# A change to a kernel

A Trainium2 kernel in raw Bass. Each change is traced through the code before it is run; then its result is given, and at the end why.

## The inputs

From the reference program:

~~~python
D_MODEL = 1024
BATCH = 1
SEQ = 256
DEPTH = 2
DEC_BATCH = 8
DEC_SEQ = 4
PAST_LEN = 2048
PAGE_SIZE = 128
N_MIXERS = 2
N_GLA_LAYERS = (DEPTH + 1) // 2
N_MLSTM_LAYERS = DEPTH // 2
N_DENSE_LAYERS = (DEPTH + 1) // 2
N_MOE_LAYERS = DEPTH // 2
QK_W = D_MODEL // 2
V_W = D_MODEL
GLA_HEADS = 4
GLA_DK = QK_W // GLA_HEADS
GLA_DV = V_W // GLA_HEADS
GLA_RANK = 16
GLA_TAU = 16.0
GLA_IN = 2 * QK_W + 2 * V_W + GLA_RANK
MLSTM_HEADS = 8
MLSTM_DK = QK_W // MLSTM_HEADS
MLSTM_DV = V_W // MLSTM_HEADS
GATE_CAP = 15.0
FORGET_BIAS = 3.0
MLSTM_IN = 2 * QK_W + 2 * V_W + 2 * MLSTM_HEADS
CHUNK = 64
D_FF = 2816
N_EXPERTS = 8
TOP_K = 2
D_FF_EXPERT = 3584
EPS = 1e-6
F32 = jnp.float32
kernel_name = 'gla_mlstm_hybrid_moe_decode_step'
~~~

The reference program's inputs, by name, type and shape:

~~~text
x_prompt: float32 [1, 256, 1024]
x_sample: float32 [8, 4, 1024]
state_gla_S: float32 [1, 8, 4, 128, 256]
state_mlstm_C: float32 [1, 8, 8, 64, 128]
state_mlstm_n: float32 [1, 8, 8, 64]
state_mlstm_m: float32 [1, 8, 8]
norm_mix: float32 [2, 1024]
norm_ffn: float32 [2, 1024]
norm_final: float32 [1024]
gla_w_in: float32 [1, 1024, 3088]
gla_w_a2: float32 [1, 16, 512]
gla_b_a: float32 [1, 512]
gla_g_norm: float32 [1, 4, 256]
gla_w_out: float32 [1, 1024, 1024]
mlstm_w_in: float32 [1, 1024, 3088]
mlstm_b_gate: float32 [1, 16]
mlstm_g_norm: float32 [1, 8, 128]
mlstm_w_out: float32 [1, 1024, 1024]
ffn_w_gu: float32 [1, 1024, 5632]
ffn_w_down: float32 [1, 2816, 1024]
moe_w_router: float32 [1, 1024, 8]
moe_b_router: float32 [1, 8]
moe_w_gu: float32 [1, 8, 1024, 7168]
moe_w_down: float32 [1, 8, 3584, 1024]
~~~

## The kernel

This version passes the check below. Parts that the changes do not touch are left out, as marked.

~~~python
from contextlib import ExitStack
import concourse.bass as bass
from concourse import mybir
F32 = mybir.dt.float32
F32R = mybir.dt.float32r
I32 = mybir.dt.int32
U32 = mybir.dt.uint32
ALU = mybir.AluOpType
ACT = mybir.ActivationFunctionType
AX_X = mybir.AxisListType.X
P = 128
D = 1024
KT = D // P
NP_, NB, NS = 256, 8, 4
NSM = NB * NS
T = NP_ + NSM
L = 128
NC = NP_ // L
TT = 3
TS = [(0, P), (P, P), (NP_, NSM)]
QK = 512
GH, GDV = 4, 256
MH, MDV = 8, 128
# ... lines 24 to 29 left out
CAP = 96
MORE = 5
ITEMS = NE + MORE + 1
SLOT = 2048
# ... lines 34 to 47 left out
WIDE = 512
STEPS = FE // WIDE
HALF = KT // 2
PER = 6 * STEPS
# ... lines 52 to 57 stand in the diff
        uses[name] = (bank, turns[bank])
        turns[bank] += 1
# ... lines 60 to 62 left out
    for layer in range(2):
# ... lines 64 to 109 left out
        else:
# ... lines 111 to 115 left out
            for hf in range(2):
# ... lines 117 to 123 stand in the diff
            use(l + f"up{c}b", 7)
# ... lines 125 to 127 left out
        use(l + "o2", 4)
# ... lines 129 to 150 stand in the diff
                base = 0 if (f % 2 == 0) else 4
# ... lines 152 to 171 left out
def trunk_kernel(nc, ins, outs):
    uses, static_turns = bank_plan()
    (y_p, y_s, S_p, C_p, n_p, m_p, S_s, C_s, n_s, m_s) = outs
    h_rows = nc.dram_tensor("h_rows", [ROWS, D], F32, kind="Internal").ap()
    x_rows = nc.dram_tensor("x_rows", [ROWS, D], F32, kind="Internal").ap()
    with ExitStack() as ctx:
        def sb(name, shape, dt=F32):
            return ctx.enter_context(nc.sbuf_tensor(name, shape, dt))
        def sem(name):
            return ctx.enter_context(nc.semaphore(name))
# ... lines 182 to 189 left out
        psum = [ctx.enter_context(nc.psum_tensor(f"bank{b}", [P, 512], F32)) for b in range(8)]
        ident = sb("ident", [P, P])
        ones = sb("ones", [P, P])
        before = sb("before", [P, P])
        causal = sb("causal", [P, P])
        causal_s = sb("causal_s", [NSM, NSM])
        batch_of = sb("batch_of", [3 * NSM, NB])
# ... lines 197 to 219 left out
        eb = sb("eb", [P, 4, NC + NB])
# ... lines 221 to 224 left out
        m_chunk = sb("m_chunk", [MH, 3, NC + NB])
# ... lines 226 to 229 left out
        n_turned = par_rows[0:4 * (NB + 1), :]
# ... lines 231 to 255 left out
        with nc.sbuf_tensor("work_split", [P, WORK], F32R) as work_split_mem:
            work_split = work_split_mem
        def area(at, *dims, rows_=P, of=None):
            n = 1
            for d in dims:
                n *= d
            v = (work if of is None else of)[0:rows_, at:at + n]
            if len(dims) == 2:
                v = v.rearrange("p (a b) -> p a b", a=dims[0])
            if len(dims) == 3:
                v = v.rearrange("p (a b c) -> p a b c", a=dims[0], b=dims[1])
            return v
# ... lines 268 to 271 left out
        kend = area(3456, 4, T)
# ... lines 273 to 296 stand in the diff
        S0 = area(16000, 2, GH, GDV)
# ... lines 298 to 305 left out
        num = area(0, MH, T)
        sq1 = area(4608, MH, T)
        mh_hi = area(12288, KT, T, of=work_split)
        mh_lo = area(14592, KT, T, of=work_split)
        mw_hi = [area(at, SLOT, of=work_split) for at in (16896, 18944, 20992)]
        mw_hi1 = [area(at, SLOT, of=work_split) for at in (8960, 16896, 18944, 20992, 16896, 18944, 20992, 16896)]
        cand_v = area(24112, 2 * TT + 1, 2, NE)
# ... lines 313 to 322 stand in the diff
        ffg = area(6336, 2, T)
# ... lines 324 to 326 left out
        def es(name, shape, dt=F32):
            return expert_mem.enter_context(nc.sbuf_tensor(name, shape, dt))
# ... lines 329 to 334 left out
        for n, a in enumerate((aT_hi, aT_lo)):
            at = 3 * WIDE + n * 4 * CAP
# ... lines 337 to 359 left out
        p_zero = sem("p_zero")
        qz_zero = sem("qz_zero")
        slot_loaded = [sem(f"slot_loaded{s}") for s in range(RING)]
        fhi_ready = sem("fhi_ready")
        flo_ready = sem("flo_ready")
# ... lines 365 to 381 left out
        osq_added = sem("osq_added")
# ... lines 383 to 390 left out
        qg_ready = sem("qg_ready")
# ... lines 392 to 397 stand in the diff
        v3hi_ready = sem("v3hi_ready")
# ... lines 399 to 406 stand in the diff
# ... lines 407 to 427 left out
        norm_ready = sem("norm_ready")
        n_new_ready = sem("n_new_ready")
        prompt_S_stored = sem("prompt_S_stored")
# ... lines 431 to 435 left out
        g_loaded = sem("g_loaded")
# ... lines 437 to 470 left out
# ... lines 471 to 477 stand in the diff
            return ring[:, s * SLOT:(s + 1) * SLOT], s
# ... lines 479 to 483 left out
        def full(name):
            b, k = uses[name]
            return bank_full[b], k + 1
        def copied(name):
            b, k = uses[name]
            return bank_free[b], k + 1
# ... lines 490 to 644 left out
        def _(gp):
# ... lines 646 to 695 left out
# ... lines 696 to 723 stand in the diff
                    n = (KT - 1) * (i - 1) + kt
                    gp.tensor_tensor(hT[:, 0, :], hT[:, 0, :], hT[:, kt, :], ALU.add).then_inc(sq_added, 1)
# ... lines 726 to 731 stand in the diff
                for a in range(2):
                    gp.dma_start(Cs[b][64 * a:64 * a + 64], by_half(ins["state_mlstm_C"][0, b], a))\
                        .then_inc(S_loaded[b], 16)
            gp.wait_ge(*full("Fw7"))
# ... lines 736 to 738 left out
# ... lines 739 to 768 stand in the diff
# ... lines 769 to 828 left out
        def _(pe):
            taken = [0]
            def begin(name):
                b, k = uses[name]
                if k:
                    pe.wait_ge(bank_free[b], k)
                return psum[b]
            def end(mm, name):
                mm.then_inc(bank_full[uses[name][0]], 1)
# ... lines 838 to 856 left out
            def norm(i, name):
                bk = begin(name)
                for kt in range(KT):
                    pe.wait_ge(sq_ready, KT * i + kt + 1)
                    mm = pe.matmul(bk[:, 0:T], ones[:, :], hT[:, kt, :], start=(kt == 0), stop=(kt == KT - 1))
                end(mm, name)
                normed[0] = i // 2
# ... lines 864 to 993 left out
                qk_tile("L0", "q", m)
# ... lines 995 to 998 left out
            qk_tile("L0", "k", 0)
# ... lines 1000 to 1004 left out
                qk_tile("L0", "k", m)
# ... lines 1006 to 1021 left out
                    r_tile("L0", 0)
# ... lines 1023 to 1026 left out
            def norm_row(l, h):
                bk = begin(f"{l}nb{h}")
                end(pe.matmul(bk[:, 0:T], head_row[:, h, :], row_parts[:, :], start=True, stop=True), f"{l}nb{h}")
            def update(l, c):
                for half, x in enumerate("ab"):
                    name = f"{l}up{c}{x}"
                    bk = begin(name)
                    for h in range(2):
                        g = 2 * half + h
# ... lines 1036 to 1051 stand in the diff
                    bk = begin(name)
                    for m in range(per):
                        g = per * half + m
                        mm = pe.matmul(bk[:, m * n:(m + 1) * n], v_tok[0:n, tt, g * P:(g + 1) * P], scores(g),
# ... lines 1056 to 1061 stand in the diff
                for half, x in enumerate("ab"):
# ... lines 1063 to 1069 left out
                pe.wait_ge(*copied(f"L0kt{tt}"))
# ... lines 1071 to 1077 stand in the diff
            own_part(1, P, lambda g: P0[:, 1, g // 2, :], ["L0o1a", "L0o1b"])
# ... lines 1079 to 1117 stand in the diff
            for c in range(FBLK):
# ... lines 1119 to 1148 left out
            qk_tile("L1", "q", 0)
            norm_of_sum(2, "L1ss")
            for m in range(1, 4):
                qk_tile("L1", "q", m)
# ... lines 1153 to 1160 left out
                qk_tile("L1", "k", m)
# ... lines 1162 to 1225 left out
            r_tile("L1", 0)
# ... lines 1227 to 1238 left out
            r_tile("L1", 1)
# ... lines 1240 to 1255 left out
            r_tile("L1", 2)
# ... lines 1257 to 1267 left out
            r_tile("L1", 3)
            def own_samples():
                pe.wait_ge(*copied("L1sc2"))
                own_part(2, NSM, lambda g: P1s[:, g, :], ["L1o2"])
                den_own(2, NP_, NSM, P1s)
                pe.wait_ge(norm_ready, NC + 1)
                for g in range(MH):
                    mm = pe.matmul(den[0:MH, NP_:T], head_col[:, g, :], qn[:, g, :], start=False, stop=True, skip_group_check=True)
                end(mm, "L1den")
# ... lines 1277 to 1282 stand in the diff
            inter = begin("L1in0")
# ... lines 1284 to 1315 stand in the diff
                    token_tile(kt)
# ... lines 1317 to 1322 left out
            for s in range(TT):
                n = TT - s
                mm = pe.matmul(bk[:, (s + 1) * NE:(TT + 1) * NE].rearrange("p (a e) -> p a e", a=n), ones[:, :],
                               chosen[:, s, :].unsqueeze(1).broadcast_to([P, n, NE]), start=False, stop=(s == TT - 1),
                               skip_group_check=True)
# ... lines 1328 to 1442 left out
        def _(ac):
# ... lines 1444 to 1448 left out
            def take(name):
                b, k = uses[name]
                ac.wait_ge(bank_full[b], k + 1)
                return psum[b]
            def free(ins_, name):
                ins_.then_inc(bank_free[uses[name][0]], 1)
# ... lines 1455 to 1460 left out
            def norm(i, name, source, readers, dst, late=1, between=(), inside={}):
# ... lines 1462 to 1478 left out
            def first_bits(g, n):
                raw, hi, _ = split_parts(g, n)
                i = PART_AT[g] + n
# ... lines 1482 to 1487 stand in the diff
                i = GATE_AT[l] + n
                ac.wait_ge(slot_loaded[i % EARLY_RING], 16 * (i // EARLY_RING + 1))
                if n >= 2:
                    ac.wait_ge(*full(f"L{l}r{2 * n - 3}"))
                ac.activation(hi, raw, ACT.Copy).then_inc(gatehi_ready, 1)
            def normed_hi(l, kts):
                for kt in kts:
                    ac.wait_ge(h_ready, KT * l + kt + 1)
                    ac.activation(th_hi[kt], hT[:, kt, :], ACT.Copy).then_inc(thi_ready, 1)
            def out_bits(l, n):
# ... lines 1498 to 1507 stand in the diff
            def gated_hi(l, o, tiles_):
                for g in tiles_:
                    ac.wait_ge(*copied(f"L{l}nb{g if l else g // 2}"))
                    ac.activation(o_hi[l][:, g, :], o[:, g, :], ACT.Copy).then_inc(ohi_ready, 1)
# ... lines 1512 to 1514 left out
            def values(l, after):
                for s in range(D // COLS):
# ... lines 1517 to 1521 left out
                    ac.activation(v_tok[0:NSM, 2, cols], bk[0:NSM, 0:COLS], ACT.Copy)
                    ac.activation(v3[:, cols], bk[0:STACK, 0:COLS], ACT.Copy).then_inc(v3hi_ready, 1)
# ... lines 1524 to 1534 stand in the diff
                if tt < 2:
                    for half, x in enumerate("ab"):
# ... lines 1537 to 1580 left out
            ac.activation(eb[:, :, NC:NC + NB], cum[:, :, NP_ + NS - 1:T:NS], ACT.Exp, bias=zero, scale=1 / TAU).then_inc(dec_ready, 1)
            ac.wait_ge(qg_ready, 1)
            ac.activation(t1[:, :, :], cum[:, :, :], ACT.Exp, bias=zero, scale=-1 / TAU).then_inc(dec_ready, 1)
            first_bits(0, 6)
            def prepare_gates(l, s):
                if s < 2:
                    normed_hi(l, range(4 * s, 4 * s + 4))
                if s in (1, 2):
                    gate_bits(l, s - 1)
            values("L0", lambda s: prepare_gates(0, s))
# ... lines 1591 to 1632 stand in the diff
# ... lines 1633 to 1665 left out
            ac.activation(k3_1[:, :], kz[0:STACK, NC, :], ACT.Copy).then_inc(k3hi_ready, 1)
# ... lines 1667 to 1670 left out
# ... lines 1671 to 1700 stand in the diff
            out_bits(1, 1)
# ... lines 1702 to 1793 left out
        def _(ve):
# ... lines 1795 to 1799 left out
            def take(name):
                b, k = uses[name]
                ve.wait_ge(bank_full[b], k + 1)
                return psum[b]
            def free(ins_, name):
                ins_.then_inc(bank_free[uses[name][0]], 1)
# ... lines 1806 to 1808 left out
            def stt(out, a, s, b, op0, op1):
                return ve.scalar_tensor_tensor(out=out, in0=a, scalar=s, in1=b, op0=op0, op1=op1)
# ... lines 1811 to 1822 left out
            def norm(i, name):
                free(ve.tensor_scalar(rbc[:, 0, :], take(name)[:, 0:T], 1.0 / D, EPS, ALU.mult, ALU.add), name)
                ve.wait_ge(inv_ready, i + 1)
                polish(rbc[:, 0, :], rbc[:, 1, :], rbc[:, 0, :],
                       lambda ins_: ins_.then_inc(rbc_ready, 1))
                ve.wait_ge(rbc_ready, i + 1)
# ... lines 1829 to 1858 left out
            def gate_lo(l, n):
                raw, hi, lo = gate_parts(l, n)
                ve.wait_ge(gatehi_ready, 4 * l + n + 1)
                ve.tensor_tensor(lo, raw, hi.bitcast(F32), ALU.subtract).then_inc(gatelo_ready, 1)
# ... lines 1863 to 1867 left out
            def out_lo(l, n):
                raw, hi, lo = out_parts(l, n)
                ve.wait_ge(outhi_ready, D // COLS * l + n + 1)
                ve.tensor_tensor(lo, raw, hi.bitcast(F32), ALU.subtract).then_inc(outlo_ready, 1)
# ... lines 1872 to 1951 left out
            value_tile("L0", 0)
            value_tile("L0", 1)
# ... lines 1954 to 1960 left out
            value_tile("L0", 2)
            ve.wait_ge(dec_ready, 5)
            ve.tensor_tensor(k0[:, :, :], k0[:, :, :], t1[:, :, :], ALU.mult).then_inc(qg_ready, 1)
            value_tile("L0", 3)
            values_lo("L0", 0, 0)
            mixer_lo(0, N_QKV - 1)
            value_tile("L0", 4)
            normed_lo(0, range(0, 4))
            values_lo("L0", 0, 1)
            value_tile("L0", 5)
            normed_lo(0, range(4, KT))
            gate_lo(0, 0)
            value_tile("L0", 6)
            values_lo("L0", 0, 2)
            value_tile("L0", 7)
# ... lines 1976 to 1986 left out
                    free(ve.tensor_tensor(P0s, bk, over_heads(causal_s[:, :], GH), ALU.mult), "L0sc2")
# ... lines 1988 to 1991 left out
            for c in range(NC):
# ... lines 1993 to 2003 left out
                if c == 0:
                    ve.wait_ge(*full("L0sc2"))
# ... lines 2006 to 2025 stand in the diff
            step(ve.tensor_tensor(rows[:, 2, :], rows[:, 2, :], rows[:, 1, :], ALU.mult))
            stt(row_parts[0:MH, :], rows[:, 2, :], 1.5, rows[:, 1, :], ALU.add, ALU.mult)
            step(stt(rows[:, 0, :], rows[:, 2, :], 1.5, rows[:, 1, :], ALU.add, ALU.mult))
# ... lines 2029 to 2034 stand in the diff
# ... lines 2035 to 2039 left out
            for m in range(KT):
# ... lines 2041 to 2052 stand in the diff
                for f in (f0, f0 + 1):
# ... lines 2054 to 2109 left out
            def both(out, x, y, op):
                for t0, t1_, c0, n in ((0, NP_, 0, NC), (NP_, T, NC, NB)):
                    w = (t1_ - t0) // n
                    ins_ = ve.tensor_tensor(rows[:, out, t0:t1_].rearrange("p (c t) -> p c t", c=n),
# ... lines 2114 to 2139 left out
                value_tile("L1", m)
            values_lo("L1", D // COLS, 0)
            mixer_lo(2, N_QKV - 1)
            value_tile("L1", 3)
            value_tile("L1", 4)
            normed_lo(1, range(0, 4))
            values_lo("L1", D // COLS, 1)
            value_tile("L1", 5)
# ... lines 2148 to 2163 left out
                    value_tile("L1", 6)
                    gate_lo(1, 0)
            values_lo("L1", D // COLS, 2)
            value_tile("L1", 7)
# ... lines 2168 to 2228 left out
            def add_memory(C, bk, half):
                v = bk[:, :].rearrange("p (j a v) -> p j a v", j=2, a=2)
                for a in range(2):
                    r = slice(64 * a, 64 * a + 64)
                    o = C[r, 2 * half:2 * half + 2, :]
                    ins_ = ve.tensor_tensor(o, o, v[r, :, a, :], ALU.add)
                return ins_
            for c in range(NC):
# ... lines 2237 to 2247 left out
                ve.tensor_tensor(n_cols[:, (c + 1) % 2].rearrange("p (j a) m -> p j a m", a=2),
                                 head_col[:, :, :].rearrange("p (j a) m -> p j a m", a=2),
                                 n_st[(c + 1) % 2].unsqueeze(2).unsqueeze(3).broadcast_to([P, 4, 2, MH]), ALU.mult)\
# ... lines 2251 to 2269 stand in the diff
                    ve.memset(slot_gate[:, :], 0.0).then_inc(pad_zero, 1)
                    step(ve.memset(lg[:, :, :], 0.0))
                    step(ve.memset(chosen[:, :, :], 0.0))
# ... lines 2273 to 2285 stand in the diff
                cols = slice(kt * P, (kt + 1) * P)
                ve.tensor_tensor(h_tok[:, 0:2, cols], x_acc[:, 0:2, cols], g_ffn[:, cols].unsqueeze(1).broadcast_to([P, 2, P]), ALU.mult)
                ve.tensor_tensor(h_tok[0:NSM, 2, cols], x_acc[0:NSM, 2, cols], g_ffn[0:NSM, cols], ALU.mult).then_inc(hg_ready, 1)
# ... lines 2289 to 2291 left out
            ve.wait_ge(g_loaded, 16)
# ... lines 2293 to 2454 left out
    arrays, ins, outs = {}, {}, []
# ... lines 2456 to 2458 left out
        ins[name] = nc.dram_tensor(f"in_{name}_dram", a.shape, _mybir.dt.from_np(a.dtype), kind="ExternalInput").ap()
# ... lines 2460 to 2464 left out
~~~

## The check

Each version is built for the chip and then run in the instruction-level simulator with its race detector on. The run must end, and the outputs must be finite and agree with the reference within bounds. A version can fail by a data race, a semaphore race, a deadlock, NaN or inf, wrong values, a read of memory that it has not written, or a refusal by the build. The simulator fills memory that was never written with NaN and refuses most reads of bytes that still belong to an earlier tile.

## Change 1, to the kernel above

~~~diff
--- before.py
+++ after.py
@@ -52,6 +52,8 @@
 WORK = 24576
 STACK = 3 * NSM
 BIG = 1024.0
+S_TURN = (6, 7, 0, 1, 2, 5, 3, 4)
+S_FIRST = 6
 def bank_plan():
     uses, turns = {}, [0] * 8
     def use(name, bank):
@@ -117,7 +119,7 @@
                 use(f"L1sc1{hf}", 3 + hf)
             use("L1db2", 5)
             use("L1sc2", 3)
-        for m in range(4):
+        for m in range(2 if layer == 0 else 4):
             pj(f"r{m}")
         for c in range(NC):
             use(l + f"up{c}a", 6)
@@ -129,22 +131,37 @@
         if layer == 1:
             use("L1den", 3)
             use("L1nt", 5)
-        use(l + "in0", 0)
         if layer == 0:
-            use(l + "in1", 1)
-        for b in range(NB):
-            pair = (6, 7) if b % 2 == 0 else (2, 3) if layer == 0 else (1, 2)
-            use(l + f"us{b}a", pair[0])
-            use(l + f"us{b}b", pair[1])
-        use(l + "r4", 0)
-        use(l + "ns", 5)
-        use(l + "r5", 1)
-        for h in range(GH if layer == 0 else MH):
-            use(l + f"nb{h}", (2, 0, 1)[h % 3])
-        use(l + "r6", 6)
-        use(l + "r7", 7)
-        for m in range(8):
-            use(l + f"w{m}", 3 + m % 5)
+            use("L0r2", 1)
+            use("L0in0", 0)
+            for p in range(NB):
+                for x, bank in zip("ab", ((6, 7), (2, 3))[p % 2]):
+                    use(f"L0us{p}{x}", bank)
+            use("L0r3", 1)
+            use("L0r4", 0)
+            use("L0ns", 5)
+            use("L0r5", 1)
+            use("L0r6", 4)
+            for h, bank in enumerate((0, 1, 0, 4)):
+                if h == 2:
+                    use("L0r7", 5)
+                use(f"L0nb{h}", bank)
+            for m, bank in enumerate((1, 5, 0, 4, 2, 3, 6, 7)):
+                use(f"L0w{m}", bank)
+        else:
+            use("L1in0", 0)
+            for p in range(NB):
+                use(f"L1us{p}", (6, 7, 1, 2)[p % 4])
+            use("L1r4", 0)
+            use("L1r5", 3)
+            use("L1ns", 5)
+            use("L1r6", 6)
+            for h in range(MH):
+                if h == 3:
+                    use("L1r7", 7)
+                use(f"L1nb{h}", (0, 5, 3)[h % 3])
+            for m in range(8):
+                use(f"L1w{m}", 3 + m % 5)
         if layer == 0:
             use("Fss", 3)
             for f in range(FFT):
@@ -273,24 +290,26 @@
         t1 = area(4608, 4, T)
         t2 = area(5760, 4, T)
         o0 = area(4608, 8, T)
-        sq0 = area(2304, 8, T)
+        sq0 = area(0, 8, T)
         gate_r = area(6912, 8, T)
         v_tok = area(9216, TT, D)
         kz = area(12288, NC + 1, QK)
         v3 = area(23552, D, rows_=STACK, of=work_split)
-        kb = area(9216, 2, QK, rows_=STACK, of=work_split)
+        v3_all = area(23552, D, of=work_split)
+        kb = area(9216, 2, QK, of=work_split)
+        kb1 = area(9216, 2, 2 * QK, of=work_split)
         k3_0 = area(3456, QK, rows_=STACK, of=work_split)
         qm0_mem = area(1152, NB * (GH * NSM + NS))
         qm0 = qm0_mem[:, 0:NB * GH * NSM].rearrange("p (b h t) -> p b h t", b=NB, h=GH)
         vT = [area(6912 + (NP_ + STACK) * n, NP_ + STACK) for n in range(4)]
         kx = area(8448, 4, STACK)
         rowx = area(8832, 2, STACK, rows_=MH)
-        o_tok0 = area(2304, D, rows_=NSM)
+        o_tok0 = area(2304, GDV)
         Ss = [area(at, GH, GDV) for at in (18048, 19072, 20096, 21120, 22144, 13824, 14848, 17024)]
         k3_1 = area(22528, QK, rows_=STACK, of=work_split)
         qm1_mem = area(4608, NB * (MH * NSM + NS))
         qm1 = qm1_mem[:, 0:NB * MH * NSM].rearrange("p (b g t) -> p b g t", b=NB, g=MH)
-        o_tok1 = area(10240, 4 * MDV, rows_=2 * NSM)
+        o_tok1 = area(12288, 2 * MDV)
         Cs = [area(18176 + 512 * b, 4, MDV) for b in range(NB)]
         P0 = area(14848, 2, GH, P)
         P0s = area(14848 + 1024, GH, NSM, rows_=NSM)
@@ -313,10 +332,10 @@
         picked = area(23552, 2 * TT + 1, MORE, 2 * NE)
         squares = area(6912, TT, D)
         g_ffn = area(23552, D)
-        out_hi = [[area(at, SLOT, of=work_split) for at in spots] for spots in ((10240, 20992, 18944, 16896), (14592, 12544, 10496, 20736))]
+        out_hi = [[area(at, SLOT, of=work_split) for at in spots] for spots in ((10240, 16896, 18944, 6912), (14592, 12544, 10496, 20736))]
         o_hi = [area(at, KT, T, of=work_split) for at in (0, 2304)]
         o_lo = [area(at, KT, T, of=work_split) for at in (2304, 4608)]
-        fw_hi = [area(at, SLOT, of=work_split) for at in (6912, 8960, 16896)]
+        fw_hi = [area(at, SLOT, of=work_split) for at in (8960, 16896, 6912)]
         ffa_hi = area(0, FFT, T, of=work_split)
         ffa_lo = [area(11296 + T * f if f < 3 else 18944 + T * (f - 3), T, of=work_split) for f in range(FFT)]
         h_hi, h_lo = mh_hi, mh_lo
@@ -392,6 +411,7 @@
         kend_ready = sem("kend_ready")
         S_loaded = [sem(f"S_loaded{b}") for b in range(NB)]
         S_stored = sem("S_stored")
+        S_last = sem("S_last")
         kb_ready = sem("kb_ready")
         kx_ready = sem("kx_ready")
         rowx_stacked = sem("rowx_stacked")
@@ -399,8 +419,7 @@
         k3hi_ready = sem("k3hi_ready")
         k3_ready = sem("k3_ready")
         qm_ready = sem("qm_ready")
-        inter_read = sem("inter_read")
-        C_scaled = sem("C_scaled")
+        own_done = sem("own_done")
         osq_ready = sem("osq_ready")
         mean_ready = sem("mean_ready")
         rowx_ready = sem("rowx_ready")
@@ -471,7 +490,7 @@
         N_CONST = 42
         N_FIRST = 5
         N_SMALL = 16 * 20
-        S_DONE = 16 * NB
+        S_DONE = 16 * S_FIRST
         C_DONE = S_DONE + 32 * NB
         def slot(i):
             s = i % EARLY_RING
@@ -696,28 +715,44 @@
             def load_S(b):
                 gp.dma_start(Ss[b], ins["state_gla_S"][0, b].rearrange("h k v -> k h v")).then_inc(S_loaded[b], 16)
             gp.wait_ge(*full("L0vt7"))
+            gp.memset(v3_all[STACK:P, :].bitcast(F32), 0.0).then_inc(p_zero, 1)
+            gp.wait_ge(p_zero, 1)
             gp.memset(P0[L // 2:P, :, :, 0:L // 2], 0.0).then_inc(p_zero, 1)
             for b in range(6):
                 load_S(b)
             gp.wait_ge(*full("L0o1b"))
             load_S(6)
+            gp.wait_ge(p_zero, 2)
+            gp.memset(kb[STACK:P, :, :].bitcast(F32), 0.0).then_inc(p_zero, 1)
+            gp.wait_ge(p_zero, 3)
             gp.wait_ge(*copied(f"L0up{NC - 1}a"))
             gp.wait_ge(*copied(f"L0up{NC - 1}b"))
             load_S(7)
             gp.dma_start(S_p[0, 0].rearrange("h k v -> k h v"), S0[:, 0]).then_inc(prompt_S_stored, 16)
-            for b in range(NB):
-                gp.wait_ge(*copied(f"L0us{b}a"))
-                gp.wait_ge(*copied(f"L0us{b}b"))
-                gp.dma_start(S_s[0, b].rearrange("h k v -> k h v"), Ss[b]).then_inc(S_stored, 16)
-            for h in range(GH):
-                gp.wait_ge(osq_ready, h + 1)
-                gp.tensor_tensor(sq0[:, 2 * h, :], sq0[:, 2 * h, :], sq0[:, 2 * h + 1, :], ALU.add).then_inc(osq_added, 1)
+            def store_S(p):
+                gp.wait_ge(*copied(f"L0us{p}a"))
+                gp.wait_ge(*copied(f"L0us{p}b"))
+                gp.dma_start(S_s[0, S_TURN[p]].rearrange("h k v -> k h v"), Ss[S_TURN[p]])\
+                    .then_inc(S_stored if p < S_FIRST else S_last, 16)
             def gate_outputs(l, o, tiles_):
                 for g in tiles_:
                     gp.wait_ge(*copied(f"L{l}r{g}"))
                     gp.wait_ge(osq_ready, (GH + g if l else g // 2) + 1)
                     gp.tensor_tensor(gate_r[:, g, :], gate_r[:, g, :], o[:, g, :], ALU.mult).then_inc(og_ready, 1)
-            gate_outputs(0, o0, range(KT))
+            store_S(0)
+            store_S(1)
+            for h in range(GH):
+                gp.wait_ge(osq_ready, h + 1)
+                gp.tensor_tensor(sq0[:, 2 * h, :], sq0[:, 2 * h, :], sq0[:, 2 * h + 1, :], ALU.add).then_inc(osq_added, 1)
+            gate_outputs(0, o0, range(3))
+            store_S(2)
+            store_S(3)
+            gate_outputs(0, o0, (3,))
+            store_S(4)
+            store_S(5)
+            gate_outputs(0, o0, range(4, KT))
+            store_S(6)
+            store_S(7)
             def add_squares(i):
                 for kt in range(1, KT):
                     gp.wait_ge(sq_ready, KT * i + kt + 1)
@@ -726,6 +761,7 @@
                     gp.wait_ge(sq_added, n)
             add_squares(1)
             gp.wait_ge(S_stored, S_DONE)
+            gp.wait_ge(S_last, 16 * (NB - S_FIRST))
             gp.wait_ge(prompt_S_stored, 16)
             add_squares(2)
             def load_C(b):
@@ -739,30 +775,39 @@
             for rows_out, done in ((h_rows, rows_zero), (x_rows, scattered)):
                 gp.dma_start(rows_out[T:ROWS, :], area(2304, D, rows_=CAP)).then_inc(done, 16)
             gp.wait_ge(*full("L1vt7"))
+            gp.memset(v3_all[STACK:P, :].bitcast(F32), 0.0).then_inc(p_zero, 1)
+            gp.wait_ge(p_zero, 4)
             for b in range(NB):
                 load_C(b)
+            gp.wait_ge(*full(f"L1up{NC - 1}b"))
+            gp.memset(kb1.bitcast(F32), 0.0).then_inc(p_zero, 1)
             gp.wait_ge(*copied(f"L1up{NC - 1}a"))
             gp.wait_ge(*copied(f"L1up{NC - 1}b"))
             for a in range(2):
                 gp.dma_start(by_half(C_p[0, 0], a), C1[64 * a:64 * a + 64, 0]).then_inc(prompt_C_stored, 16)
-            for b in range(NB):
-                gp.wait_ge(*copied(f"L1us{b}a"))
-                gp.wait_ge(*copied(f"L1us{b}b"))
+            def store_C(b):
+                gp.wait_ge(*copied(f"L1us{b}"))
                 for a in range(2):
                     gp.dma_start(by_half(C_s[0, b], a), Cs[b][64 * a:64 * a + 64]).then_inc(S_stored, 16)
-            gp.dma_start(g_ffn, ins["norm_ffn"][1:2, :].broadcast_to([P, D])).then_inc(g_loaded, 16)
             gp.wait_ge(*copied("L1nt"))
             gp.dma_start(n_s[0].rearrange("b (j a) k -> (b j) (a k)", a=2), n_turned[0:4 * NB, :]).then_inc(small_stored, 16)
             gp.dma_start(n_p[0, 0].rearrange("(j a) k -> j (a k)", a=2), n_turned[4 * NB:4 * (NB + 1), :]).then_inc(small_stored, 16)
             gp.dma_start(m_s[0].rearrange("b h -> h b"), m_chunk[:, 1, NC:NC + NB], allow_slow_non_contiguous=True).then_inc(small_stored, 16)
             gp.dma_start(m_p[0, 0].rearrange("(h a) -> h a", a=1), m_chunk[:, 1, NC - 1:NC], allow_slow_non_contiguous=True).then_inc(small_stored, 16)
-            gate_outputs(1, num, range(6))
+            for b in range(4):
+                store_C(b)
+            gate_outputs(1, num, range(4))
+            for b in range(4, NB - 1):
+                store_C(b)
+            gate_outputs(1, num, (4,))
+            store_C(NB - 1)
+            gp.dma_start(g_ffn, ins["norm_ffn"][1:2, :].broadcast_to([P, D])).then_inc(g_loaded, 16)
+            gate_outputs(1, num, range(5, KT))
             gp.wait_ge(small_stored, 16 * 4)
             gp.wait_ge(prompt_C_stored, 32)
             gp.wait_ge(S_stored, C_DONE)
             gp.memset(x_acc[:, 2, :], 0.0).then_inc(tok_cleared, 1)
             gp.memset(h_tok[:, 2, :], 0.0).then_inc(tok_cleared, 1)
-            gate_outputs(1, num, (6, 7))
             gp.iota(gate_token[:, :, 1:2], [[P, TT], [0, 1]], -MANY, 1, **small).then_inc(tok_ready, 1)
             gp.iota(pad_row[:, :], [[0, 1]], T, 1, **small).then_inc(tok_ready, 1)
             gp.memset(turn_mark[:, :], 0.0).then_inc(marked, 1)
@@ -1036,16 +1081,23 @@
                         mm = pe.matmul(bk[:, h * 256:(h + 1) * 256], kz[:, c, g * P:(g + 1) * P],
                                        v_tok[:, c, g * 256:(g + 1) * 256], start=True, stop=True)
                     end(mm, name)
-            def update_sample(l, b, n_before):
-                pe.wait_ge(kb_ready, n_before + b + 1)
+            def update_sample0(p):
+                pe.wait_ge(kb_ready, p + 1)
                 for half, x in enumerate("ab"):
-                    name = f"{l}us{b}{x}"
+                    name = f"L0us{p}{x}"
                     bk = begin(name)
                     for h in range(2):
                         g = 2 * half + h
-                        mm = pe.matmul(bk[:, h * 256:(h + 1) * 256], kb[:, b % 2, g * P:(g + 1) * P],
-                                       v3[:, g * 256:(g + 1) * 256], start=True, stop=True)
+                        mm = pe.matmul(bk[:, h * 256:(h + 1) * 256], kb[:, p % 2, g * P:(g + 1) * P],
+                                       v3_all[:, g * 256:(g + 1) * 256], start=True, stop=True)
                     end(mm, name)
+            def update_sample1(p):
+                pe.wait_ge(kb_ready, NB + p + 1)
+                bk = begin(f"L1us{p}")
+                for g in range(MH):
+                    mm = pe.matmul(bk[:, g // 2 * MDV:(g // 2 + 1) * MDV], kb1[:, p % 2, g * P:(g + 1) * P],
+                                   v3_all[:, g * MDV:(g + 1) * MDV], start=(g == 0), stop=(g == MH - 1), skip_group_check=True)
+                end(mm, f"L1us{p}")
             def own_part(tt, n, scores, names, done=False):
                 per = 8 // len(names)
                 for half, name in enumerate(names):
@@ -1056,6 +1108,7 @@
                                        start=(m == 0), stop=done, skip_group_check=True)
                     if done:
                         end(mm, name)
+                return mm
             def state_part(l, c, state, query):
                 pe.wait_ge(*copied(f"{l}up{c - 1}a"))
                 pe.wait_ge(*copied(f"{l}up{c - 1}b"))
@@ -1071,7 +1124,7 @@
             values_ready("L0")
             update("L0", 0)
             r_tile("L0", 1)
-            pe.wait_ge(p_zero, 1)
+            pe.wait_ge(p_zero, 2)
             pe.wait_ge(*copied("L0sc0"))
             own_part(0, P, lambda g: P0[:, 0, g // 2, :], ["L0o0a", "L0o0b"], done=True)
             pe.wait_ge(*copied("L0sc1"))
@@ -1079,39 +1132,48 @@
             state_part("L0", 1, lambda g: S0[:, 1, g // 2, (g % 2) * P:(g % 2 + 1) * P], lambda g: q0[:, g // 2, L:2 * L])
             update("L0", 1)
             r_tile("L0", 2)
-            r_tile("L0", 3)
+            pe.wait_ge(*copied("L0sc2"))
+            own_part(2, NSM, lambda g: P0s[:, g // 2, :], ["L0o2"]).then_inc(own_done, 1)
             pe.wait_ge(qm_ready, 1)
             for s in range(D // COLS):
                 pe.wait_ge(*copied(f"L0v{s}2"))
-            inter = [begin(f"L0in{x}") for x in range(2)]
+            inter = begin("L0in0")
             for b in range(NB):
                 pe.wait_ge(S_loaded[b], 16)
                 for h in range(GH):
-                    mm = pe.matmul(inter[h // 2][0:NSM, (h % 2) * GDV:(h % 2 + 1) * GDV], qm0[:, b, h, :], Ss[b][:, h, :],
-                                   start=(b == 0 and h % 2 == 0), stop=(b == NB - 1), skip_group_check=True)
-                    if b == NB - 1 and h % 2:
-                        end(mm, f"L0in{h // 2}")
-                update_sample("L0", b, 0)
-                if b == 0:
-                    pe.wait_ge(*copied("L0sc2"))
-                    own_part(2, NSM, lambda g: P0s[:, g // 2, :], ["L0o2"])
-            for g in range(8):
-                pe.wait_ge(*copied(f"L0in{g // 4}"))
-                mm = pe.matmul(psum[uses["L0o2"][0]][:, g * NSM:(g + 1) * NSM], o_tok0[:, g * P:(g + 1) * P], ident[0:NSM, 0:NSM],
+                    mm = pe.matmul(inter[h * NSM:(h + 1) * NSM, 0:GDV], qm0[:, b, h, :], Ss[b][:, h, :],
+                                   start=(b == 0), stop=(b == NB - 1), skip_group_check=True)
+            end(mm, "L0in0")
+            pe.wait_ge(p_zero, 3)
+            update_sample0(0)
+            update_sample0(1)
+            r_tile("L0", 3)
+            pe.wait_ge(*copied("L0in0"))
+            by_half_head = psum[uses["L0o2"][0]][:, 0:8 * NSM].rearrange("p (h a t) -> p a h t", h=GH, a=2)
+            for a in range(2):
+                mm = pe.matmul(by_half_head[:, a], o_tok0[:, a * P:(a + 1) * P], ident[:, :],
                                start=False, stop=True, skip_group_check=True)
             end(mm, "L0o2")
+            update_sample0(2)
+            update_sample0(3)
             r_tile("L0", 4)
+            update_sample0(4)
+            update_sample0(5)
             bk = begin("L0ns")
             for h in range(GH):
                 pe.wait_ge(osq_added, h + 1)
                 mm = pe.matmul(bk[0:MH, 0:T], head_col[:, h, :], sq0[:, 2 * h, :], start=(h == 0), stop=(h == GH - 1))
             end(mm, "L0ns")
             r_tile("L0", 5)
+            update_sample0(6)
+            update_sample0(7)
+            r_tile("L0", 6)
             pe.wait_ge(f_ready, 1)
-            for h in range(GH):
-                norm_row("L0", h)
-                if h in (1, 2):
-                    r_tile("L0", 5 + h)
+            norm_row("L0", 0)
+            norm_row("L0", 1)
+            r_tile("L0", 7)
+            norm_row("L0", 2)
+            norm_row("L0", 3)
             out_proj(0)
             for m in out_tiles(0):
                 pass
@@ -1277,6 +1339,7 @@
                 pe.wait_ge(n_new_ready, 1)
                 bk = begin("L1nt")
                 end(pe.transpose(bk[0:4 * (NB + 1), 0:P], n_all[:, :, :].rearrange("p b j -> p (b j)"), ident[:, :]), "L1nt")
+            own_samples()
             pe.wait_ge(qm_ready, 2)
             for s in range(D // COLS):
                 pe.wait_ge(*copied(f"L1v{s}2"))
@@ -1284,32 +1347,35 @@
             for b in range(NB):
                 pe.wait_ge(S_loaded[b], 16 + 32)
                 for j in range(4):
-                    mm = pe.matmul(inter[0:2 * NSM, j * MDV:(j + 1) * MDV], qm1[:, b, 2 * j:2 * j + 2, :], Cs[b][:, j, :],
-                                   start=(b == 0 and j == 0), stop=(b == NB - 1), skip_group_check=True)
-                if b < NB - 1:
-                    mm.then_inc(inter_read, 1)
-                else:
-                    end(mm, "L1in0")
-                update_sample("L1", b, NB)
-                if b == 0:
-                    own_samples()
+                    r = j % 2 * 2 * NSM
+                    mm = pe.matmul(inter[r:r + 2 * NSM, j // 2 * MDV:(j // 2 + 1) * MDV], qm1[:, b, 2 * j:2 * j + 2, :], Cs[b][:, j, :],
+                                   start=(b == 0 and j < 2), stop=(b == NB - 1), skip_group_check=True)
+            end(mm, "L1in0")
+            pe.wait_ge(p_zero, 5)
+            update_sample1(0)
+            update_sample1(1)
+            r_tile("L1", 4)
             pe.wait_ge(*copied("L1in0"))
-            for j in range(4):
-                mm = pe.matmul(psum[uses["L1o2"][0]][:, 2 * j * NSM:2 * (j + 1) * NSM], o_tok1[:, j * P:(j + 1) * P],
-                               ident[0:2 * NSM, 0:2 * NSM], start=False, stop=True, skip_group_check=True)
+            for a in range(2):
+                mm = pe.matmul(psum[uses["L1o2"][0]][:, a * P:(a + 1) * P], o_tok1[:, a * P:(a + 1) * P],
+                               ident[:, :], start=False, stop=True, skip_group_check=True)
             end(mm, "L1o2")
-            r_tile("L1", 4)
+            for p in range(2, 6):
+                update_sample1(p)
+            r_tile("L1", 5)
             bk = begin("L1ns")
             for g in range(MH):
                 pe.wait_ge(osq_ready, GH + g + 1)
                 mm = pe.matmul(bk[0:MH, 0:T], head_col[:, g, :], sq1[:, g, :], start=(g == 0), stop=(g == 7))
             end(mm, "L1ns")
-            r_tile("L1", 5)
+            update_sample1(6)
+            update_sample1(7)
+            r_tile("L1", 6)
             pe.wait_ge(f_ready, 2)
             for h in range(MH):
                 norm_row("L1", h)
-                if h in (2, 5):
-                    r_tile("L1", 6 + h // 5)
+                if h == 2:
+                    r_tile("L1", 7)
             out_proj(1)
             for m in out_tiles(1):
                 for kt in token_after[m]:
@@ -1482,6 +1548,8 @@
                 ac.wait_ge(slot_loaded[i % EARLY_RING], 16 * (i // EARLY_RING + 1))
                 if n >= HI_SLOTS:
                     ac.wait_ge(*static_loads[i - HI_SLOTS][1])
+                elif g == 1:
+                    ac.wait_ge(*full(f"L0w{(1, 3, 7)[n]}"))
                 ac.activation(hi, raw, ACT.Copy).then_inc(fhi_ready, 1)
             def gate_bits(l, n):
                 raw, hi, _ = gate_parts(l, n)
@@ -1498,10 +1566,15 @@
                 raw, hi, _ = out_parts(l, n)
                 i = OUT_AT[l] + n
                 ac.wait_ge(slot_loaded[i % EARLY_RING], 16 * (i // EARLY_RING + 1))
+                if l == 0 and n == 0:
+                    ac.wait_ge(own_done, 1)
                 if l == 0 and n == 1:
                     ac.wait_ge(S_stored, S_DONE)
+                    ac.wait_ge(prompt_S_stored, 16)
                 if l == 0 and n == 3:
-                    ac.wait_ge(prompt_S_stored, 16)
+                    ac.wait_ge(*copied(f"L0nb{GH - 1}"))
+                if l == 1 and n == 0:
+                    ac.wait_ge(*full("L1den"))
                 if l == 1 and n == 3:
                     ac.wait_ge(S_stored, C_DONE)
                 ac.activation(hi, raw, ACT.Copy).then_inc(outhi_ready, 1)
@@ -1524,11 +1597,19 @@
                     if s == 0:
                         first_bits(2 * int(l[1]), 7)
                     after(s)
-            def sample_keys(l, b, n_before):
+            def sample_keys0(p):
+                b = S_TURN[p]
+                if p >= 2:
+                    ac.wait_ge(*full(f"L0us{p - 2}b"))
+                ac.activation(kb[0:STACK, p % 2, :], k3_0[:, :].bitcast(F32), ACT.Copy, scale=batch_of[:, b:b + 1]).then_inc(kb_ready, 1)
+            def sample_keys1(b):
                 if b >= 2:
-                    ac.wait_ge(*full(f"{l}us{b - 2}b"))
-                ac.activation(kb[:, b % 2, :], (k3_0 if l == "L0" else k3_1)[:, :].bitcast(F32), ACT.Copy,
-                              scale=batch_of[:, b:b + 1]).then_inc(kb_ready, 1)
+                    ac.wait_ge(*full(f"L1us{b - 2}"))
+                for a in range(2):
+                    out = kb1[0:STACK, b % 2, :].rearrange("p (j c k) -> p j c k", j=4, c=4)[:, :, 3 * a, :]
+                    ins_ = ac.activation(out, k3_1[:, :].bitcast(F32).rearrange("p (j c k) -> p j c k", j=4, c=2)[:, :, a, :], ACT.Copy,
+                                         scale=batch_of[:, b:b + 1])
+                ins_.then_inc(kb_ready, 1)
             def gate(l, m, func):
                 free(ac.activation(gate_r[:, m, :], take(f"{l}r{m}")[:, 0:T], func, bias=zero), f"{l}r{m}")
             def output(l, o, tt):
@@ -1591,42 +1672,43 @@
             ac.activation(k3_0[:, :], take("L0kt2")[0:STACK, :], ACT.Copy).then_inc(k3hi_ready, 1)
             gate("L0", 0, ACT.Silu)
             gate("L0", 1, ACT.Silu)
-            gate_bits(0, 2)
             ac.wait_ge(qg_ready, 2)
             output("L0", o0, 0)
+            gate_bits(0, 2)
             output("L0", o0, 1)
             ac.wait_ge(*full("L0up0b"))
             ac.wait_ge(*copied("L0kt2"))
-            sample_keys("L0", 0, 0)
-            sample_keys("L0", 1, 0)
+            sample_keys0(0)
+            sample_keys0(1)
             gate("L0", 2, ACT.Silu)
+            out_bits(0, 0)
+            free(ac.activation(o_tok0[:, :], take("L0in0")[:, 0:GDV], ACT.Copy), "L0in0")
+            sample_keys0(2)
+            sample_keys0(3)
             gate("L0", 3, ACT.Silu)
-            gate_bits(0, 3)
-            for b in range(2, NB):
-                sample_keys("L0", b, 0)
-                if b == NB - 4:
-                    out_bits(0, 0)
-            for x in range(2):
-                free(ac.activation(o_tok0[:, x * 512:(x + 1) * 512], take(f"L0in{x}")[0:NSM, :], ACT.Copy), f"L0in{x}")
             output("L0", o0, 2)
             ac.wait_ge(*copied("L0o2"))
             ac.wait_ge(*copied("L0o1b"))
             ac.wait_ge(*full("L0sc2"))
             for h in range(GH):
                 ac.activation(sq0[:, 2 * h:2 * h + 2, :], o0[:, 2 * h:2 * h + 2, :], ACT.Square, bias=zero).then_inc(osq_ready, 1)
+            sample_keys0(4)
+            sample_keys0(5)
+            gate_bits(0, 3)
             gate("L0", 4, ACT.Silu)
+            sample_keys0(6)
+            sample_keys0(7)
+            gate("L0", 5, ACT.Silu)
             head_norm(1)
-            gate("L0", 5, ACT.Silu)
-            gated_hi(0, o0, (0, 1))
             gate("L0", 6, ACT.Silu)
-            gated_hi(0, o0, (2, 3))
+            gated_hi(0, o0, (0, 1, 2, 3))
             gate("L0", 7, ACT.Silu)
             out_bits(0, 1)
             gated_hi(0, o0, (4, 5, 6, 7))
             out_bits(0, 2)
             out_bits(0, 3)
             first_bits(1, 0)
-            norm(1, "Fss", "L0w", "L0r7", h_hi, between=(2,), inside={1: lambda: first_bits(1, 1)})
+            norm(1, "Fss", "L0w", "L0r7", h_hi, between=(2,), inside={3: lambda: first_bits(1, 1)})
             for f in range(FFT):
                 ac.wait_ge(*copied(f"Fg{f}"))
                 ac.activation(ffg[:, f % 2, :], ffg[:, f % 2, :], ACT.Silu, bias=zero).then_inc(fsilu_ready, 1)
@@ -1671,30 +1753,29 @@
             gate("L1", 2, ACT.Sigmoid)
             output("L1", num, 0)
             output("L1", num, 1)
-            ac.wait_ge(*full("L1up0b"))
+            ac.wait_ge(p_zero, 5)
             ac.wait_ge(k3_ready, 1)
-            sample_keys("L1", 0, NB)
-            sample_keys("L1", 1, NB)
+            sample_keys1(0)
+            sample_keys1(1)
             gate("L1", 3, ACT.Sigmoid)
+            out_bits(1, 0)
             gate_bits(1, 3)
-            for b in range(NB):
-                ac.wait_ge(*((inter_read, b + 1) if b < NB - 1 else full("L1in0")))
-                for j in range(4):
-                    ins_ = ac.activation(Cs[b][:, j, :], Cs[b][:, j, :], ACT.Copy, scale=eb[:, j, NC + b:NC + b + 1])
-                ins_.then_inc(C_scaled, 1)
-                if b + 2 < NB:
-                    sample_keys("L1", b + 2, NB)
-            free(ac.activation(o_tok1[:, :], take("L1in0")[0:2 * NSM, :], ACT.Copy), "L1in0")
+            free(ac.activation(o_tok1[:, :], take("L1in0")[:, 0:2 * MDV], ACT.Copy), "L1in0")
+            sample_keys1(2)
+            sample_keys1(3)
+            gate("L1", 4, ACT.Sigmoid)
             output("L1", num, 2)
+            sample_keys1(4)
+            sample_keys1(5)
             ac.wait_ge(*copied("L1o2"))
             ac.wait_ge(*copied("L1o1b"))
             ac.wait_ge(qw_ready, 8)
             for h in range(MH):
                 ac.activation(sq1[:, h, :], num[:, h, :], ACT.Square, bias=zero).then_inc(osq_ready, 1)
-            gate("L1", 4, ACT.Sigmoid)
-            out_bits(1, 0)
+            sample_keys1(6)
+            sample_keys1(7)
+            gate("L1", 5, ACT.Sigmoid)
             head_norm(2)
-            gate("L1", 5, ACT.Sigmoid)
             gated_hi(1, num, (0, 1))
             gate("L1", 6, ACT.Sigmoid)
             gated_hi(1, num, (2,))
@@ -2006,20 +2087,23 @@
                     step(ve.memset(qm0_mem, 0.0))
                     out = qm0_mem.rearrange("p (b x) -> p b x", b=NB)[:, :, 0:GH * NSM].rearrange("p b (h t) -> p b h t", h=GH)[:, :, :, 0:NS]
                     ve.tensor_copy(out, q0[:, :, NP_:T].rearrange("p h (b i) -> p b h i", b=NB)).then_inc(qm_ready, 1)
-            gate_lo(0, 2)
-            gate_lo(0, 3)
-            for b in range(NB):
+                    gate_lo(0, 2)
+            out_lo(0, 0)
+            def keep_state(p):
+                b = S_TURN[p]
                 ve.wait_ge(S_loaded[b], 16)
                 for half, x in enumerate("ab"):
-                    name = f"L0us{b}{x}"
+                    name = f"L0us{p}{x}"
                     bk = take(name)
                     for a in range(2):
                         h = 2 * half + a
                         ins_ = stt(Ss[b][:, h, :], Ss[b][:, h, :], eb[:, h, NC + b:NC + b + 1], bk[:, a * 256:(a + 1) * 256],
                                    ALU.mult, ALU.add)
                     free(ins_, name)
-            out_lo(0, 0)
+            for p in range(S_FIRST):
+                keep_state(p)
             ve.tensor_scalar(rows[:, 0, :], take("L0ns")[0:MH, 0:T], 1.0 / GDV, EPS, ALU.mult, ALU.add).then_inc(mean_ready, 1)
+            gate_lo(0, 3)
             ve.wait_ge(mean_ready, 1)
             ve.wait_ge(rowx_ready, 1)
             step(stt(rows[:, 2, :], rows[:, 0, :], -0.5, rows[:, 1, :], ALU.mult, ALU.mult))
@@ -2029,6 +2113,8 @@
             row_lo(row_parts, rows[:, 0, :], f_ready)
             ve.tensor_copy(m_chunk[:, 2, 0:1], rows[:, 2, 0:1]).then_inc(bank_free[uses["L0ns"][0]], 1)
             gated("L0", o0, GH, 2, 36)
+            for p in range(S_FIRST, NB):
+                keep_state(p)
             def last_bits(n):
                 raw, hi, lo = split_parts(1, n)
                 ve.wait_ge(fhi_ready, PART_BEFORE[1] + n + 1)
@@ -2041,12 +2127,13 @@
                 residual("L0w", (m,))
                 if m:
                     input_lo(1, h_hi, h_lo, m - 1)
-                if m == 2:
+                if m == 4:
                     last_bits(1)
             input_lo(1, h_hi, h_lo, KT - 1)
             last_bits(2)
             norm(1, "Fss")
             ve.wait_ge(prompt_S_stored, 16)
+            ve.wait_ge(S_last, 16 * (NB - S_FIRST))
             for f0 in range(0, FFT, 2):
                 for f in (f0, f0 + 1):
                     free(ve.tensor_tensor(ffg[:, f % 2, :], take(f"Fg{f}")[:, 0:T], rbc[:, 1, :], ALU.mult), f"Fg{f}")
@@ -2251,19 +2338,25 @@
                     .then_inc(norm_ready, 1)
                 if c == 0:
                     sample_queries()
+            ve.tensor_copy(m_chunk[:, 2, 0:1], m_chunk[:, 1, 0:1]).then_inc(norm_ready, 1)
             gate_lo(1, 2)
-            ve.tensor_copy(m_chunk[:, 2, 0:1], m_chunk[:, 1, 0:1]).then_inc(norm_ready, 1)
+            free(ve.tensor_copy(n_turned[:, :], take("L1nt")[0:4 * (NB + 1), 0:P]), "L1nt")
+            out_lo(1, 0)
             gate_lo(1, 3)
-            for b in range(NB):
-                ve.wait_ge(C_scaled, b + 1)
-                for half, x in enumerate("ab"):
-                    free(add_memory(Cs[b], take(f"L1us{b}{x}"), half), f"L1us{b}{x}")
-                if b == 1:
-                    free(ve.tensor_copy(n_turned[:, :], take("L1nt")[0:4 * (NB + 1), 0:P]), "L1nt")
+            def keep_memory(b):
+                ve.wait_ge(S_loaded[b], 16 + 32)
+                bk = take(f"L1us{b}")
+                for j in range(4):
+                    ins_ = stt(Cs[b][:, j, :], Cs[b][:, j, :], eb[:, j, NC + b:NC + b + 1], bk[:, j * MDV:(j + 1) * MDV], ALU.mult, ALU.add)
+                free(ins_, f"L1us{b}")
+            keep_memory(0)
+            keep_memory(1)
             free_step(ve.tensor_copy(rows[:, 8, :], take("L1den")[0:MH, 0:T]), "L1den")
             step(stt(rows[:, 9, :], rows[:, 8, :], -1.0, rows[:, 8, :], ALU.mult, ALU.max))
             step(ve.tensor_tensor(rows[:, 9, :], rows[:, 9, :], rows[:, 6, :], ALU.max))
             step(ve.reciprocal(rows[:, 9, :], rows[:, 9, :]))
+            for b in range(2, 6):
+                keep_memory(b)
             def clear_rows(h):
                 if h == 5:
                     ve.memset(selT[:, :].bitcast(F32), 0.0).then_inc(pad_zero, 1)
@@ -2273,13 +2366,14 @@
             free_step(ve.tensor_tensor(rows[:, 0, :], take("L1ns")[0:MH, 0:T], rows[:, 9, :], ALU.mult), "L1ns")
             step(ve.tensor_tensor(rows[:, 0, :], rows[:, 0, :], rows[:, 9, :], ALU.mult))
             ve.tensor_scalar(rows[:, 0, :], rows[:, 0, :], 1.0 / MDV, EPS, ALU.mult, ALU.add).then_inc(mean_ready, 1)
+            keep_memory(6)
             ve.wait_ge(mean_ready, 2)
             ve.wait_ge(rowx_ready, 2)
             polish(rows[:, 0, :], rows[:, 1, :], rows[:, 2, :], step)
             ve.tensor_tensor(row_parts[0:MH, :], rows[:, 1, :], rows[:, 9, :], ALU.mult)
             step(ve.tensor_tensor(rows[:, 0, :], rows[:, 1, :], rows[:, 9, :], ALU.mult))
             row_lo(row_parts, rows[:, 0, :], f_ready)
-            out_lo(1, 0)
+            keep_memory(7)
             gated("L1", num, MH, 1, 44, clear_rows)
             def token_gain(kt):
                 ve.wait_ge(*copied(f"Mx{kt}"))
~~~

### Trace

1. The hunks, in order.
 - Bank plan: `S_TURN`, `S_FIRST = 6`; L0r2, r3, r6, r7, nb and most w tiles get new banks; layer 1 samples use one bank each.
 - Areas: `sq0` at 0, `v3_all`, `kb` on 128 rows, `kb1`, smaller `o_tok0` and `o_tok1`, `out_hi[0]`, `fw_hi`.
 - Semaphores: `S_last` and `own_done` added; `inter_read` and `C_scaled` removed; `S_DONE` is 96.
 - GpSimd: memsets of pad rows, counted on `p_zero` (1 to 5); stores interleaved with `gate_outputs`.
 - TensorE: `update_sample0/1`, quadrant-stacked `inter`, new turns of r, ns and nb.
 - ScalarE: new waits in `first_bits` and `out_bits`, new `sample_keys0/1`, new order.
 - VectorE: `keep_state`, `keep_memory`, moved `gate_lo` and `out_lo`, `last_bits(1)` at m = 4.

2. Does the L0 bank plan match TensorE's issue order? Bank 0: plan in0, r4, nb0, nb2, w2; issue is the same. Bank 1: r2, r3, r5, nb1, w0; same. Bank 4: o2, r6, nb3, w3; same. Bank 5: ns, r7, w1; same. Banks 6/7 take us0, us2, us4, us6, then w6/w7; banks 2/3 take us1, us3, us5, us7, then w4/w5. The turn counts agree.

3. L1: bank 0 has in0, r4, nb0, nb3, nb6. Leaving out the w tiles, bank 3 has L1den, r5, nb2, nb5. Bank 5 has nt, ns, nb1, nb4, nb7. Banks 6, 7, 1, 2 have us0/us4 then r6, us1/us5 then r7, us2/us6, us3/us7. TensorE issues us5, then r5 and ns, then us6, us7, r6, nb0..2, r7, so each bank keeps its planned order. The `pj` helper's banks are left out, as is its rotation after two fewer calls.

4. L0 inter accumulation. `inter[h*NSM:(h+1)*NSM, 0:GDV]` with `start=(b == 0)` writes partitions 32h..32h+31. Does h = 1 clear h = 0's bits? The Trainium skill's PSUM page says `first_mm` clears bank × quadrants written, and each h has its own quadrant. All 128 rows by 256 columns are written before `o_tok0` reads them. The transpose puts (h, t) at column h·64 + a·32 + t, which is (2h+a)·32, the column of g in `own_part`. Its bits were set by `own_part(2)`, and nothing else issues into bank 4 between.

5. L1 inter. r is 0 or 64, start for b = 0 and j < 2. j = 0 clears rows 0..63, j = 1 clears rows 64..127, j = 2 and 3 write columns 128..255 with clear bits and overwrite. For j = 3, a' = 1 the transpose lands at 128 + 64 + 32 = 224 = 7·32, head 7.

6. `update_sample1`: kb1 column block g is 128 wide; `c = 3a` fills columns 0..63 for even g and 64..127 for odd g. g = 0 starts, g = 1 adds to the same 128 columns, g = 2 overwrites clear bits. The halves match Cs rows 64a. The zero halves come from the memset of all kb1; ScalarE waits `p_zero, 5` before writing, TensorE too. k3_1 rows are 96, so rows 96..127 remain zero.

7. `p_zero` counts. v3_all pads 1, P0 2, kb pads 3, layer 1 v3 4, kb1 5; GpSimd waits between each, except that count 4 follows an earlier wait for 3. TensorE's P0 wait became 2 and its kb wait 3. Counts agree, and v3_all pads are covered since 3 > 1.

8. Is kb or kb1 written while v_tok is read? kb (9216..10240) is v_tok chunk 0. GpSimd waits full L0o1b, behind update 0 and own_part(0). ScalarE's rows follow `output("L0", o0, 0)`, whose take covers own_part(0), and full L0up0b. kb1 (9216..11264) also covers chunk 1; GpSimd waits full L1up1b. Layer 1's own_part(1) position is in lines left out; `state_part` for chunk 1 needs the state before update 1, and layer 0 places it before.

9. `sq0` at 0..2304 covers qm0 (1152..2208) and, at its start, presumably q0. ScalarE writes after output of L0o2, which TensorE ends after all inter matmuls and state_part. Later `o_hi[0]` at 0 waits for copied nb, behind the L0ns matmuls. `o_lo[0]` covers k3_0 (3456): nb0 is issued after us7, which waited kb_ready 8, the last read of k3_0.

10. out_hi[0] slots. 10240..12288: v_tok chunks 1, 2; `own_done` fires on the last own_part(2) matmul, after update 1, and the PE page says matmuls complete in order. 16896..18944: S0, Ss[7], Ss[0]. 18944..20992: Ss[0], Ss[1], Ss[2]. The first six turns store 6, 7, 0, 1, 2, 5, so S_stored 96 plus `prompt_S_stored` covers both. 6912..8960: gate_r, released by copied nb3. The mh areas 12288..16896 meet Ss[5] and Ss[6], also stored. Only Ss[3], Ss[4] (21120..23168) remain for `S_last`; ffa_lo meets them, and VectorE waits S_last 32.

11. S_stored: 96 + 8·32 = 352 = C_DONE. Waits are on full totals, so the DMA page's warning about partial counts does not bite.

12. fw_hi: 8960..11008 meets kb and out slot 0, waits full L0w1; 16896 is slot 1, waits w3; 6912 is slot 3, waits w7. With two w tiles per slot, each last reader is covered. `last_bits(1)` moves 2 to 4 as `inside` moves 1 to 3, the same offset.

13. Layer 1 out slot 0 (14592..16640) now waits full L1den: after it TensorE reads such areas as qm1, Cs, kb1 and v3, which lie outside this slot. Slot 2 (10496..12544) meets kb1 and o_tok1, but follows nb waits, behind us7. g_ffn at 23552 follows store_C(7), behind v3_all's last read.

14. Deadlock in L0? TensorE us2 needs VectorE's us0; VectorE first needs out_lo(0,0), thus ScalarE out_bits, thus own_done, issued before inter. ScalarE keys2 needs us0b, issued without keys2. L0ns needs GpSimd squares, after stores 0 and 1 only. r6 needs gate_lo(0,3), placed after take L0ns, which precedes r6. GpSimd gates 4..7 need r7, whose gate ScalarE issues after `gated_hi` of 0 to 3, which waits for copied nb1, and VectorE's read of nb1 needs og 4; those came earlier. No cycle.

15. Deadlock in L1? VectorE out_lo(1,0) needs L1den, which needs norm_ready 3, moved ahead of gate_lo(1,2). keep_memory(6) needs us6, after L1ns, whose osq comes from ScalarE before keys6. r5 needs L1den freed, after keep 0 and 1 only. store_C(7) needs keep 7, before `gated`. No cycle.

16. Weighing: the riskiest access is kb1's memset over v_tok chunk 1, closed by `gp.wait_ge(*full(f"L1up{NC - 1}b"))` so far as the printed order shows. The hidden `pj` banks and the 3-D output against 2-D `ident` leave some doubt. The forecast is a pass.

Verdict before the run: it passes the check (chance of passing: 73 in 100).

### Result

The version failed with a data race.

~~~text
RaceCondition: Single-core race (core 0)
WRITE(work_split) without proper synchronization with prior op READ(work_split) which is DVE instruction #350, but this WRITE is only synchronized with DVE instructions through #348.
Prior Instruction I-8394 : DVE TensorTensor wait:S[fhi_ready]>=41 out=[dt.float32r@ring_lo_set+2048:[[14336, 128], [1, 1536]]] in=[dt.float32@ring_set+2048:[[14336, 128], [1, 1536]], dt.float32@work_split_set+8960:[[24576, 128], [1, 1536]]] op=AluOpType.subtract  update:S[flo_ready]++1
Current Instruction I-7014 : ACT Activation wait:S[slot_loaded2]>=208 out=[dt.float32r@work_split_set+8960:[[24576, 128], [1, 2048]]] in=[dt.float32@ring_set+4096:[[14336, 128], [1, 2048]], 0, 1, 0] func=ActivationFunctionType.Copy  update:S[fhi_ready]++1
~~~

## Trying a fix

The WRITE is ScalarE's `Copy` of 2048 columns from ring offset 4096 to `work_split` 8960, after `slot_loaded2` 208. The prior READ is VectorE's subtraction at the same 8960, 1536 columns wide, instruction #350, behind `fhi_ready` 41. The write is ordered only through #348. Both sides fit printed spots: `fw_hi[0]` and `mw_hi1[0]` start at 8960. Likely the read is the last feed-forward part and the write is the first layer 1 mixer part. If parts rotate over `fw_hi` by three, that last part has index 0. The change moved index 0 from 6912 to 8960, so the newest part now sits where the next group writes first. One repair is to leave 8960 to an older part. Restoring the rotation does so for all later reuse, whereas a wait at `Fw7` might block VectorE through the norm. The start must then follow: index 0 meets `out_hi[0][3]`, index 1 slot 0, index 2 slot 1, so the waits become `(7, 1, 3)`.

~~~diff
--- before.py
+++ after.py
@@ -336,5 +336,5 @@
         o_hi = [area(at, KT, T, of=work_split) for at in (0, 2304)]
         o_lo = [area(at, KT, T, of=work_split) for at in (2304, 4608)]
-        fw_hi = [area(at, SLOT, of=work_split) for at in (8960, 16896, 6912)]
+        fw_hi = [area(at, SLOT, of=work_split) for at in (6912, 8960, 16896)]
         ffa_hi = area(0, FFT, T, of=work_split)
         ffa_lo = [area(11296 + T * f if f < 3 else 18944 + T * (f - 3), T, of=work_split) for f in range(FFT)]
@@ -1550,5 +1550,5 @@
                     ac.wait_ge(*static_loads[i - HI_SLOTS][1])
                 elif g == 1:
-                    ac.wait_ge(*full(f"L0w{(1, 3, 7)[n]}"))
+                    ac.wait_ge(*full(f"L0w{(7, 1, 3)[n]}"))
                 ac.activation(hi, raw, ACT.Copy).then_inc(fhi_ready, 1)
             def gate_bits(l, n):
~~~

The end of the feed-forward block regains the rotation of the passing kernel, so 8960 holds an older part when layer 1 writes it. At the start, part 0 waits for `L0w7`. The eight `L0w` tiles use eight different banks and need no residual, so no cycle appears unless a left-out `out_lo(0, 3)` follows the wait for part 0. Layer 1 may still hide another fault of the large change. A pass is more likely than not. Chance of passing: 72 in 100.

The patched version passed the check.

The run confirms that restoring the order of `fw_hi`, with the waits `(7, 1, 3)`, closes the race; the patched version was not run on a chip. It cures the fault but gives up the change's new buffer order, and feed-forward part 0 now waits for `L0w7` instead of `L0w1`. The rotation by three and the identity of both parts were guessed from left-out lines. A wait for `Fw7` before the first part of group 2 is another place to mend, untested here.

## Why change 1 failed

A reused buffer needs an order from its last readers to its next writer. In `first_bits`, a part with `n < HI_SLOTS` outside group 1 gets, as far as the printed lines show, only its own load's semaphore. Before the change the first two layer 1 parts fell on `fw_hi[1]` and `fw_hi[2]`. The Trainium skill's architecture page says that engines run in parallel and synchronise only through semaphores, so on a chip the subtract could also read the new bits in place of the old high bits (not run).

The trace in hindsight. Step 12 stopped too early. It tested `fw_hi` only against what came before ("meets kb and out slot 0, waits full L0w1"), and its "each last reader is covered" speaks only of the layer 0 projection tiles. It did not ask who writes 8960 and 16896 after the feed-forward block, though `mw_hi1` is printed, unchanged, and starts with those two addresses.

Comparing the two lists before and after gives indices 1 and 2 against 0 and 1, so the first mixer part no longer succeeds the same feed-forward part. The printed guard, `if n >= HI_SLOTS` with `elif g == 1`, gives the first parts of group 2 no wait for a reader.

Step 16 then ranked the `kb1` memset as the riskiest access and left this pairing out of its doubts. The patched version keeps that memset as it was and passes.

To carry over. When a change permutes the addresses of a rotating buffer, check the next user of each address as well as the previous one. Where that user's first writes wait only for their own load, compare which old slot they fall on before and after.
